# A change to a kernel

A Trainium2 kernel in raw Bass. Each change is traced through the code before it is run; then its result is given, and at the end why.

## The inputs

From the reference program:

~~~python
D_MODEL = 1024
BATCH = 1
SEQ = 512
DEPTH = 1
CONV_CH = D_MODEL // 2
CONV_WIDTH = 31
N_HEADS = 8
HEAD_DIM = 64
ATTN_WIDTH = N_HEADS * HEAD_DIM
D_FF = ((8 * D_MODEL // 3 + 255) // 256) * 256
Q_BLOCK = 128
EPS = 1e-6
COL_SIZES = (2 * CONV_CH,
             ATTN_WIDTH,
             ATTN_WIDTH,
             ATTN_WIDTH,
             N_HEADS,
             D_MODEL,
             D_MODEL)
IN_COLS = sum(COL_SIZES)
COL_SPLITS = tuple(int(s) for s in np.cumsum(COL_SIZES)[:-1])
CHUNK = 64
N_MEM = 256
MIX_WIDTH = D_MODEL
M_WIDTH = MIX_WIDTH // 2
M_HEADS = 4
M_HDIM = M_WIDTH // M_HEADS
M_CONV = 4
F_BIAS_LO = 3.0
F_BIAS_HI = 6.0
R_WIDTH = MIX_WIDTH - M_WIDTH
R_HDIM = 64
R_HEADS = R_WIDTH // R_HDIM
R_DECAY_LORA = 64
R_AAA_LORA = 64
R_GATE_LORA = 160
DECAY_SCALE = math.exp(-0.5)
X_HEADS = 4
X_HDIM = D_MODEL // X_HEADS
D_FF_2 = 2816
FFN_CONV = 3
NORM_EPS = 1e-6
GN_EPS = 64e-5
M_COLS = 4 * M_WIDTH + 2 * M_HEADS
IN_COLS_2 = M_COLS + R_COLS
def setup_inputs(seed=0):
    out = dict(first_inputs(seed))
    for name, value in second_inputs(seed + 1).items():
        if name != "x":
            out[name + "_2"] = value
    return out
def setup_inputs(seed=0):
    import zlib
    import numpy as np
    out = dict(_drawn_inputs(seed))
    spreads = {}
    factors = {'g_mix': 4.263,
     'g_conv_ln': 4.723,
     'b_conv_ln': 5.06,
     'g_q': 8.0,
     'g_k': 8.0,
     'g_ffn': 3.035,
     'norm_mix_2': 3.423,
     'm_conv_b_2': 23.921,
     'm_norm_g_2': 8.0,
     'r_a0_2': 3.574,
     'r_kk_2': 22.079,
     'r_ka_2': 2.732,
     'r_gn_g_2': 8.0,
     'r_gn_b_2': 8.0,
     'norm_x_2': 8.0,
     'norm_mem_2': 8.0,
     'norm_ffn_2': 12.408,
     'f_conv_b_2': 33.767,
     'norm_final_2': 22.146}
    for name, (base, spread) in spreads.items():
        noise = np.random.default_rng([zlib.crc32(name.encode()), seed]).standard_normal(out[name].shape)
        drawn = base * np.exp(spread * noise) if base else spread * noise
        out[name] = __import__('jax').numpy.asarray(drawn.astype(out[name].dtype))
    for name, factor in factors.items():
        out[name] = (out[name] * factor).astype(out[name].dtype)
    return out
~~~

## The kernel

This version passes the check below. Parts that the changes do not touch are left out, as marked.

~~~python
from contextlib import ExitStack
import math
import concourse.bass as bass
from concourse import mybir
F32 = mybir.dt.float32
F32R = mybir.dt.float32r
BF16 = mybir.dt.bfloat16
ALU = mybir.AluOpType
ACT = mybir.ActivationFunctionType
AX = mybir.AxisListType
P = 128
D = 1024
T = 512
# ... lines 14 to 25 left out
MH = 4
M_COLS = 4 * 512 + 2 * MH
R_COLS = 3 * 512 + 64 + 64 + 160
DECAY = math.exp(-0.5)
GN_EPS = 64e-5
CH = 64
NC = T // CH
M_TOK = 256
XH, XHD = 4, 256
TABLE_A = [("g_mix", 8), ("b_dw", 4), ("g_conv_ln", 4), ("b_conv_ln", 4), ("g_ffn", 8), ("norm_mix_2", 8),
           ("m_conv_b_2", 8), ("m_norm_g_2", 4), ("r_mu_2", 14), ("r_mu_tail", 1), ("r_w0_2", 4), ("r_a0_2", 4), ("r_kk_2", 4),
           ("r_ka_2", 4), ("r_rk_2", 4), ("r_gn_g_2", 4), ("r_gn_b_2", 4), ("norm_x_2", 8), ("norm_mem_2", 8),
           ("norm_ffn_2", 8), ("norm_final_2", 8), ("g_q", 1), ("g_k", 1)]
# ... lines 39 to 46 stand in the diff
    at = [n for n, _ in SPREADS].index(name)
    return sum(n for _, n in SPREADS[:at]) + k + 1
def pairs_of(name, k=0):
    of_pairs = [(n, c) for n, c in SPREADS if n.split()[0] in ("qk", "kk", "y")]
    at = [n for n, _ in of_pairs].index(name)
    return sum(c for _, c in of_pairs[:at]) + k + 1
class Steps:
    def __init__(self, eng, sem):
        self.eng, self.sem, self.n = eng, sem, 0
    def __call__(self, ins):
        ins.then_inc(self.sem, 1)
# ... lines 58 to 64 left out
def build(nc, d, out, stop=None):
    ctx = ExitStack()
    with ctx:
        def sb(name, shape, dt=F32, where=ctx):
            return where.enter_context(nc.sbuf_tensor(name, shape, dt))
        def sem(name):
            return ctx.enter_context(nc.semaphore(name))
# ... lines 72 to 76 left out
        ones = sb("ones", [P, P])
        halves = sb("halves", [P, P])
        upto = sb("upto", [P, P])
        before = sb("before", [P, P])
# ... lines 81 to 83 left out
        rms_inv = sb("rms_inv", [P, T])
# ... lines 85 to 94 left out
        tmp = sb("tmp", [P, 2, T])
        with ExitStack() as ph:
            glu = sb("glu", [P, 4, T + PAD], where=ph)
            conv = sb("conv", [P, 4, T], where=ph)
            qkv = sb("qkv", [P, 12, T], where=ph)
            v_tok = sb("v_tok", [P, TB, 512], where=ph)
            sig = sb("sig", [P, 16, T], where=ph)
            br_hi = sb("br_hi", [P, 4, T], F32R, where=ph)
            br_lo = sb("br_lo", [P, 4, T], F32R, where=ph)
            lf = sb("lf", [P, 4, TB, 8], where=ph)
            csum = sb("csum", [P, TB, 8], where=ph)
            neg_c = sb("neg_c", [P, T], where=ph)
            stat = sb("stat", [P, 3, 4], where=ph)
        diag = rms_inv[:, 0:2 * P].rearrange("p (a b) -> p a b", a=2)
        def score(n):
            return (conv, tmp)[n % 4 // 2][:, n % 2, :]
        with ExitStack() as ph:
            hid_hi = sb("hid_hi", [P, FT, T], F32R, where=ph)
            hid_lo = sb("hid_lo", [P, FT, T], F32R, where=ph)
# ... lines 114 to 119 stand in the diff
            flat = mix[rows, at:at + size]
            if len(dims) == 1:
                return flat
            return flat.rearrange(f"p ({' '.join(names)}) -> p {' '.join(names)}", **dict(zip(names, dims)))
        rkv = part(0, 12, T)
        lora = part(6144, 3, T)
        sw = part(7680, 4, T)
        rate = part(9728, 4, T)
        ptT = part(7680, 4, T)
        decay_e = part(9728, 2, T)
        rows_whole = part(10752, 2, T)
        rows = part(10752, 2, T, rows=slice(0, MH))
        m_qk = part(11776, 8, T)
        m_v = part(15872, 4, T)
        m_h = part(15872, 4, T)
        m_vtok = part(17920, TB, 512)
        m_o = part(19968, 4, T)
# ... lines 137 to 153 stand in the diff
        state = part(6144, 2, 4, CH)
        with ExitStack() as ph:
            q_x = sb("q_x", [P, KT, T], where=ph)
            mem_rows = sb("mem_rows", [P, 2, D], where=ph)
            memT = sb("memT", [P, KT, M_TOK], where=ph)
            mem_hi = sb("mem_hi", [P, KT, M_TOK], F32R, where=ph)
            mem_lo = sb("mem_lo", [P, KT, M_TOK], F32R, where=ph)
            kv_x = sb("kv_x", [P, 16, M_TOK], where=ph)
            v_xtok = sb("v_xtok", [P, 2, D], where=ph)
            x_s = sb("x_s", [P, 4, M_TOK], where=ph)
            x_pT = sb("x_pT", [P, 2, 2, T], where=ph)
            x_stat = sb("x_stat", [P, 3, 4], where=ph)
            x_diag = sb("x_diag", [P, 2, P], where=ph)
        with ExitStack() as ph:
            hid2_hi = sb("hid2_hi", [P, FT, T], F32R, where=ph)
            hid2_lo = sb("hid2_lo", [P, FT, T], F32R, where=ph)
            gpad = sb("gpad", [P, 2, T + 2], where=ph)
            gconv = sb("gconv", [P, 2, T], where=ph)
        with ExitStack() as ph:
            out_rows = sb("out_rows", [P, TB, D], where=ph)
            y_fin = sb("y_fin", [P, KT, T], where=ph)
        lin = ctx.enter_context(nc.psum_tensor("lin", [P, 4, T], F32))
        aux = ctx.enter_context(nc.psum_tensor("aux", [P, 4, T], F32))
# ... lines 177 to 235 left out
        inv_ready, wide_ready, pairs_ready = sem("inv_ready"), sem("wide_ready"), sem("pairs_ready")
# ... lines 237 to 259 left out
        def col(name, j):
            t, r, _ = place[name]
            return tab[:, t, r + j:r + j + 1]
# ... lines 263 to 270 left out
        def round_unit(layer, i, k):
# ... lines 272 to 284 left out
            nc.scalar.activation(w_hi[:, s, 0:n, :], w_raw[:, s, 0:n, :], ACT.Copy).then_inc(w_high, 1)
# ... lines 286 to 306 left out
        def pool_linear(layer):
            with nc.gpsimd.Fori(0, layer.bodies) as i:
                for k in range(layer.per):
                    n, s = layer.unit(k)[2], k % RING
                    nc.gpsimd.wait_ge(w_high, i * layer.per + (layer.u0 + k + 1))
                    nc.gpsimd.tensor_tensor(w_lo[:, s, 0:n, :], w_raw[:, s, 0:n, :], w_hi[:, s, 0:n, :].bitcast(F32),
                                            ALU.subtract).then_inc(w_low, 1)
# ... lines 314 to 341 left out
        def take_eight(layer):
            def take(i, s):
                slab_ready(nc.scalar, layer, 0, 0)
                nc.scalar.activation(rms_inv[0:8, :], lin[0:8, 0, :], ACT.Copy).then_inc(f_rows, 1)
# ... lines 346 to 362 left out
        def act_norm_square(m, after):
            for k in range(KT):
# ... lines 365 to 370 left out
                nc.scalar.activation(tmp[:, k % 2, :], xT[:, k, :], ACT.Square).then_inc(n_square, 1)
# ... lines 372 to 375 left out
        def act_norm_high(m):
            for k in range(KT):
                nc.scalar.wait_ge(n_scaled, KT * m + k + 1)
                nc.scalar.activation(act_hi[:, k, :], tmp[:, k % 2, :], ACT.Copy).then_inc(n_high, 1)
# ... lines 380 to 383 left out
        def token_sums(to, squares, groups=1):
# ... lines 385 to 388 left out
        def spread_tokens(to, at, blocks=TB):
# ... lines 390 to 392 left out
            last.then_inc(wide_ready, 1)
        def repeat_pair(to, at):
            nc.scalar.activation(to.rearrange("p (b g c) -> p b g c", b=TB, g=2),
                                 inv[:, at:at + 2 * TB].rearrange("p (b g) -> p b g", g=2).unsqueeze(3)
                                 .broadcast_to([P, TB, 2, CH]), ACT.Copy).then_inc(pairs_ready, 1)
        def spread_pair(to, repeated):
            for b in range(TB):
                last = nc.tensor.matmul(to[:, b * P:(b + 1) * P], repeated[:, b * P:(b + 1) * P], ident[:, :], start=True,
                                        stop=True)
            last.then_inc(wide_ready, 1)
        def pe_norm(m):
            nc.tensor.wait_ge(n_added, KT * (m + 1))
            token_sums(aux[:, 0, :], rms_inv).then_inc(n_summed, 1)
            nc.tensor.wait_ge(inv_ready, inverse_of(f"norm {m}"))
            spread_tokens(aux[:, 1, :], 0)
        def dve_norm(m, gain, step, to=None):
            v = nc.vector
            for k in range(KT):
                v.wait_ge(n_square, KT * m + k + 1)
                if k == 0:
                    v.tensor_copy(rms_inv[:, :], tmp[:, 0, :]).then_inc(n_added, 1)
                else:
                    v.wait_ge(n_added, KT * m + k)
                    v.tensor_tensor(rms_inv[:, :], rms_inv[:, :], tmp[:, k % 2, :], ALU.add).then_inc(n_added, 1)
            v.wait_ge(n_root, m + 1)
            v.reciprocal(inv[:, 0:TB], root[:, 0:TB]).then_inc(inv_ready, 1)
            v.wait_ge(wide_ready, spread_of(f"norm {m}"))
# ... lines 420 to 443 left out
        (two_in, masks_ready, r_act, r_pre, r_sig, kk_square, kk_sum, kk_floor, kk_root, z_cum, z_exp, packed, bonus_in,
         bonus_sum, bonus_done) = (sem(n) for n in (
# ... lines 446 to 455 left out
        def act_mix(act, step):
# ... lines 457 to 469 left out
            def take_qk(i, s):
                slab_ready(act, m_qk_l, i, s)
                for t in range(2):
# ... lines 473 to 475 left out
                    act.activation(pad[:, t, 3:3 + T], lin[:, 2 * s + t, :], ACT.Copy).then_inc(bank_free[s], 1)
                    if q >= 2:
                        silu(q - 2)
            def take_vo(i, s):
                slab_ready(act, m_vo_l, i, s)
                for t in range(2):
                    q = 2 * s + t
                    if i == 0:
                        act.activation(m_v[:, q, :], lin[:, q, :], ACT.Copy).then_inc(bank_free[s], 1)
                    else:
                        act.activation(m_o[:, q, :], lin[:, q, :], ACT.Sigmoid).then_inc(bank_free[s], 1)
            def take_shift(layer, i, s, t, q):
                if q >= 2:
                    act.wait_ge(r_shift, q - 1)
                act.activation(pad[:, q % 2, 3:3 + T], lin[:, 2 * s + t, :], ACT.Copy).then_inc(bank_free[s], 1)
# ... lines 491 to 510 left out
            act.activation(mg[:, 1, :, :], mg[:, 2, :, :], ACT.Ln, bias=ones[:, 0:1]).then_inc(f_ln, 1)
            for b in range(TB):
                act.wait_ge(v_turned, TB + b + 1)
                act.activation(m_vtok[:, b, :], aux[:, 2 + b % 2, :], ACT.Copy).then_inc(v_done, 1)
            act.wait_ge(em_turned, 1)
            step(act.activation(root[:, 28:44], lin[:, 3, 0:16], ACT.Exp))
            def copy_head(h):
                act.wait_ge(m_pv, TB * h + TB)
                act.activation(m_h[:, h, :], lin[:, 2 * (h % 2), :], ACT.Copy).then_inc(m_head, 1)
# ... lines 520 to 531 left out
            for h in range(MH):
# ... lines 533 to 535 left out
                act.activation(tmp[:, h % 2, :], m_h[:, h, :], ACT.Square).then_inc(gn_square, 1)
            act.wait_ge(gn_var, MH)
            act.activation(root[:, 44:60], lin[:, 3, 0:16], ACT.Sqrt, scale=1.0 / P, bias=eps_col[:, 0:1])\
               .then_inc(gn_root, 1)
            act.wait_ge(gn_var, MH)
            act.activation(tmp[64:128, 0, :], lora[0:64, 0, :], ACT.Copy, scale=0.0)
            act.activation(tmp[0:64, 1, :], lora[0:64, 0, :], ACT.Copy, scale=0.0)
            act.activation(tmp[64:128, 1, :], lora[64:128, 0, :], ACT.Copy)
            act.activation(tmp[0:64, 0, :], lora[0:64, 0, :], ACT.Tanh).then_inc(r_act, 1)
            act.activation(lora[:, 1:3, :], lora[:, 1:3, :], ACT.Sigmoid).then_inc(r_act, 1)
            for q in range(8):
                act.wait_ge(r_pre, q + 1)
                act.activation((sw, rate)[q % 2][:, q // 2, :], aux[:, q % 4, :], ACT.Sigmoid,
                               bias=col(("r_w0_2", "r_a0_2")[q % 2], q // 2)).then_inc(r_sig, 1)
            for p in range(4):
                if p < 2:
                    act.wait_ge(r_pre, 7 + p)
                else:
                    act.wait_ge(kk_sum, p - 1)
                act.activation(tmp[:, p % 2, :], rkv[:, 4 + p, :], ACT.Square, scale=col("r_kk_2", p))\
# ... lines 556 to 577 stand in the diff
                        act.activation(BKt[:, pl, 4 * b:4 * b + 4, :],
                                       aux[:, 2 * (pl % 2) + b, :].rearrange("p (c n) -> p c n", n=P), ACT.Copy)\
                           .then_inc(bt_done, 1)
                for pl in range(2):
                    act.wait_ge(x_first, 2 * half + pl + 1)
                    act.activation(X[pl][half64], (aux, lin)[pl][half64, 2:4, :].rearrange("p a (u n) -> p (a u) n", n=CH),
                                   ACT.Copy).then_inc(x_copied, 1)
                for pl in range(2):
                    for b in range(2):
                        n = 4 * half + 2 * pl + b
                        act.wait_ge(uv_turned, n + 1)
                        act.activation(UV[64:128, 4 * b:4 * b + 4, 2 * pl:2 * pl + 2, :],
                                       aux[64:128, 2 * pl + b, :].rearrange("p (c g n) -> p c g n", c=4, g=2), ACT.Copy)\
# ... lines 591 to 599 stand in the diff
                    act.activation(y_sb[:, pl, :], lin[:, pl, :], ACT.Copy).then_inc(y_copied, 1)
                for pl in range(2):
                    p = 2 * half + pl
                    act.wait_ge(y_centered, p + 1)
                    act.activation(tmp[:, pl, :], y_sb[:, pl, :], ACT.Square).then_inc(y_square, 1)
                act.wait_ge(y_var, 2 * half + 2)
                act.activation(root[:, 44:60], aux[:, 1, 0:16], ACT.Sqrt, scale=1.0 / CH, bias=eps_col[:, 1:2])\
                   .then_inc(y_root, 1)
                act.wait_ge(inv_ready, inverse_of(f"y {half}"))
                for pl in range(2):
                    repeat_pair(tmp[:, pl, :], 44 + 8 * pl)
# ... lines 611 to 615 left out
            act.activation(root[:, 8:10], aux[:, 2, 0:2], ACT.Sqrt, scale=1.0 / D, bias=eps_col[:, 0:1])\
               .then_inc(mem_root, 1)
            act_linear(mix_out_l, unroll=True)
        def pe_mix(pe):
# ... lines 620 to 651 left out
            def weigh(n):
# ... lines 653 to 656 left out
                to = lin[:, 2 * (h % 2), j * P:T]
# ... lines 658 to 682 left out
            pe.wait_ge(inv_ready, inverse_of("m"))
            for h in range(MH + 1):
# ... lines 685 to 688 left out
                if h:
# ... lines 690 to 692 left out
                    pe.matmul(aux[:, 2 + (h - 1) % 2, :], ones[:, :], m_h[:, h - 1, :], start=True, stop=True)\
                      .then_inc(gn_mean, 1)
            for h in range(MH):
                pe.wait_ge(gn_square, h + 1)
                token_sums(lin[:, 3, TB * h:TB * (h + 1)], tmp[:, h % 2, :]).then_inc(gn_var, 1)
            pe.wait_ge(inv_ready, inverse_of("gn"))
            for h in range(MH):
# ... lines 700 to 702 left out
            pe.wait_ge(gn_done, MH)
            pe.wait_ge(r_act, 2)
            for q in range(8):
                if q >= 4:
                    pe.wait_ge(r_sig, q - 3)
                pe.matmul(aux[:, q % 4, :], up_w[:, q // 2 * P:(q // 2 + 1) * P], tmp[:, q % 2, :], start=True,
                          stop=True).then_inc(r_pre, 1)
            pe.wait_ge(r_sig, 8)
# ... lines 711 to 729 stand in the diff
                                                BK[:, pl, 4 * b + c, :, :].rearrange("p a b -> p (a b)"), ident[:, :])
                        last.then_inc(bt_turned, 1)
                for pl in range(2):
                    if pl:
                        pe.wait_ge(g_masked, 4 * (2 * half + 1))
                    for b in range(2):
                        for c in range(4):
                            for hh in range(2):
# ... lines 738 to 744 stand in the diff
                bank = (aux, lin)
                pe.wait_ge(bt_done, 4 * (half + 1))
                def units(pl, first, lhs, rhs):
                    for u in range(16):
                        last = pe.matmul(bank[pl][half64, first + u // 8, u % 8 * CH:(u % 8 + 1) * CH], lhs(u), rhs(u),
                                         start=True, stop=True)
# ... lines 751 to 755 left out
                for m in range(5):
                    for pl in range(2):
# ... lines 758 to 763 left out
                        units(pl, 0, lambda u: G[:, pl, u // NC, u % NC, CH:2 * CH], lambda u: X[pl][:, u, :])\
# ... lines 765 to 780 left out
                for c in range(NC):
                    n = NC * half + c
                    s_now = state[:, c % 2, :, :]
                    if c:
                        pe.wait_ge(s_new, (NC + 1) * half + c + 1)
                    else:
                        pe.wait_ge(s_new, (NC + 1) * half + 1)
# ... lines 788 to 794 stand in the diff
                    for g in range(4):
                        pl, hh = g // 2, g % 2
                        last = pe.matmul(aux[half64, 1, g * CH:(g + 1) * CH], G[:, pl, hh, c, CH:2 * CH],
                                         w_sb(half)[:, g, :], start=True, stop=True)
                    last.then_inc(u_sum, 1)
                    pe.wait_ge(u_taken, n + 1)
                    for g in range(4):
                        last = pe.matmul(aux[:, 2, g * CH:(g + 1) * CH], BKt[:, g // 2, c, :], UV[:, c, g, :],
                                         start=True, stop=True)
                    last.then_inc(s_sum, 1)
# ... lines 805 to 813 stand in the diff
                    pe.wait_ge(y_copied, p + 1)
                    if pl:
                        pe.wait_ge(y_centered, p)
                    pe.matmul(aux[:, 0, :], halves[:, :], y_sb[:, pl, :], start=True, stop=True).then_inc(y_mean, 1)
                for pl in range(2):
                    p = 2 * half + pl
                    pe.wait_ge(y_square, p + 1)
                    token_sums(aux[:, 1, 8 * pl:8 * pl + 8], tmp[:, pl, :], 2).then_inc(y_var, 1)
# ... lines 822 to 825 left out
                for pl in range(2):
                    pe.wait_ge(pairs_ready, pairs_of(f"y {half}", pl))
                    spread_pair(aux[:, pl, :], tmp[:, pl, :])
# ... lines 829 to 832 left out
        def pool_masks(pool, step):
# ... lines 834 to 837 left out
            for r in (0, 64):
                rws = slice(r, r + 64)
                pool.tensor_copy(g_mask[rws, 0:CH], upto[rws, r:r + CH])
                step(pool.tensor_copy(g_mask[rws, CH:2 * CH], before[rws, r:r + CH]))
            for m in range(6):
# ... lines 843 to 851 left out
                                        pattern=[[-2 * b, n], [0, b]], channel_multiplier=1))
                ins = pool.affine_select(out=cols, in_=cols, compare_op=ALU.is_ge, fill=0.0, base=first + b - 1,
                                         pattern=[[2 * b, n], [0, b]], channel_multiplier=-1)
                step(ins)
            pool.nop().then_inc(masks_ready, 1)
# ... lines 857 to 863 stand in the diff
                slab_ready(dve, m_qk_l, q // 4, q // 2 % 2)
                tile_taken(dve, m_qk_l, q // 4, q // 2 % 2, q % 2)
                for j in range(4):
                    tap = tab[:, 2, 8 * j + q:8 * j + q + 1]
                    if j == 0:
                        step(dve.tensor_scalar(m_qk[:, q, :], pad[:, q % 2, 0:T], tap, col("m_conv_b_2", q), ALU.mult,
                                               ALU.add))
                    else:
                        ins = dve.scalar_tensor_tensor(m_qk[:, q, :], pad[:, q % 2, j:j + T], tap, m_qk[:, q, :],
                                                       ALU.mult, ALU.add)
                        if j < 3:
                            step(ins)
                ins.then_inc(m_conv, 1)
            for q in range(15):
# ... lines 878 to 881 left out
                to = rkv[:, q, :] if q < 12 else lora[:, q - 12, :]
# ... lines 883 to 887 left out
            dve.tensor_tensor(mg[:, 0, :, :], aux[:, 1, 0:32].rearrange("p (b h) -> p b h", h=8),
                              f_bias[:, 1:2, :].broadcast_to([P, TB, 8]), ALU.add).then_inc(f_biased, 1)
# ... lines 890 to 894 left out
            dve.tensor_tensor(mg[:, 4, :, 0:MH], mg[:, 0, :, 0:MH], b_sum, ALU.subtract).then_inc(u_ready, 1)
            dve.tensor_copy(mg[:, 4, :, MH:2 * MH], b_sum).then_inc(u_ready, 1)
# ... lines 897 to 914 left out
            dve.reciprocal(inv[:, 12:28], root[:, 12:28]).then_inc(inv_ready, 1)
            dve.wait_ge(m_head, MH)
            for h in range(MH + 1):
                if h < MH:
                    dve.wait_ge(wide_ready, spread_of("m", h))
                    dve.tensor_tensor(m_h[:, h, :], aux[:, h % 2, :], m_h[:, h, :], ALU.mult).then_inc(m_normed, 1)
                if h:
                    dve.wait_ge(gn_mean, h)
                    dve.scalar_tensor_tensor(m_h[:, h - 1, :], aux[:, 2 + (h - 1) % 2, :], -1.0 / P, m_h[:, h - 1, :],
                                             ALU.mult, ALU.add).then_inc(gn_centered, 1)
            dve.wait_ge(gn_centered, MH)
            for h in range(MH):
                ins = dve.scalar_tensor_tensor(m_o[:, h, :], m_h[:, h, :], col("m_norm_g_2", h), m_o[:, h, :], ALU.mult,
                                               ALU.mult)
            step(ins)
            dve.wait_ge(gn_root, 1)
            dve.reciprocal(inv[:, 44:60], root[:, 44:60]).then_inc(inv_ready, 1)
            for h in range(MH):
                dve.wait_ge(wide_ready, spread_of("gn", h))
# ... lines 934 to 936 left out
                dve.tensor_tensor(act_lo[:, h, :], m_o[:, h, :], act_hi[:, h, :].bitcast(F32), ALU.subtract)\
                   .then_inc(mix_ready, 1)
            dve.wait_ge(r_sig, 8)
            dve.wait_ge(masks_ready, 1)
            dve.wait_ge(kk_sum, 4)
# ... lines 942 to 979 stand in the diff
                            dve.wait_ge(g_built, 4 * (2 * half + pl) + 2 * b + hh + 1)
                            dve.tensor_tensor(G[:, pl, hh, 4 * b:4 * b + 4, :],
                                              lin[:, 2 * hh + b, :].rearrange("p (c n) -> p c n", n=P),
                                              g_mask.unsqueeze(1).broadcast_to([P, 4, P]), ALU.mult)\
                               .then_inc(g_masked, 1)
                dve.wait_ge(g_masked, 8 * (half + 1))
                wide = lambda ap: ap.unsqueeze(1).broadcast_to([CH, 16, CH])
                for pl in range(2):
                    lbt = G[half64, pl, :, :, CH:2 * CH].rearrange("p a c n -> p (a c) n")
                    step(dve.tensor_tensor(XT[pl][half64], lbt, wide(level[:, 0, :]), ALU.mult))
                    dve.tensor_tensor(XT[pl][half64], wide(ident[half64, 0:CH]), XT[pl][half64], ALU.subtract).then_inc(xt_first, 1)
                bank = (aux, lin)
                banks = lambda pl, a: bank[pl][half64, a:a + 2, :].rearrange("p a (u n) -> p (a u) n", n=CH)
                for m in range(5):
                    for pl in range(2):
                        n = (5 * half + m) * 2 + pl
                        dve.wait_ge(iv_y, n + 1)
                        dve.tensor_tensor(T1(half, pl)[half64], banks(pl, 0), wide(level[:, m + 1, :]), ALU.mult)\
                           .then_inc(iv_t, 1)
                    for pl in range(2):
                        n = (5 * half + m) * 2 + pl
                        if m < 4:
                            dve.wait_ge(iv_x, (4 * half + m) * 2 + pl + 1)
                            dve.tensor_tensor(X[pl][half64], X[pl][half64], banks(pl, 2), ALU.subtract).then_inc(iv_xd, 1)
                        dve.wait_ge(iv_xt, n + 1)
                        if m < 4:
                            dve.tensor_tensor(XT[pl][half64], XT[pl][half64], banks(pl, 0), ALU.subtract).then_inc(iv_xtd, 1)
                        else:
                            lbt = G[half64, pl, :, :, CH:2 * CH].rearrange("p a c n -> p (a c) n")
                            dve.tensor_tensor(lbt, banks(pl, 0), XT[pl][half64], ALU.subtract).then_inc(iv_xtd, 1)
                dve.wait_ge(iv_xtd, 10 * (half + 1))
                dve.memset(w_sb(half)[64:128], 0.0)
                dve.memset(UV[0:64, :, :, :], 0.0).then_inc(uv_zero, 1)
# ... lines 1013 to 1021 stand in the diff
                    nxt = state[:, (c + 1) % 2, :, :]
                    step(dve.tensor_tensor(nxt, state[:, c % 2, :, :],
                                           aux[:, 2, 0:256].rearrange("p (g n) -> p g n", n=CH), ALU.add))
# ... lines 1025 to 1030 stand in the diff
                    dve.scalar_tensor_tensor(y_sb[:, pl, :], aux[:, 0, :], -1.0 / CH, y_sb[:, pl, :], ALU.mult, ALU.add)\
                       .then_inc(y_centered, 1)
                dve.wait_ge(y_root, half + 1)
                dve.reciprocal(inv[:, 44:60], root[:, 44:60]).then_inc(inv_ready, 1)
                for pl in range(2):
                    p = 2 * half + pl
                    y = y_sb[:, pl, :]
                    dve.wait_ge(wide_ready, spread_of(f"y {half}", pl))
                    step(dve.scalar_tensor_tensor(y, y, col("r_gn_g_2", p), aux[:, pl, :], ALU.mult, ALU.mult))
                    step(dve.scalar_tensor_tensor(y, y, col("r_gn_b_2", p), rkv[:, p, :], ALU.add, ALU.add))
# ... lines 1041 to 1043 left out
                    dve.tensor_tensor(act_lo[:, 4 + p, :], y, act_hi[:, 4 + p, :].bitcast(F32), ALU.subtract)\
# ... lines 1045 to 1054 left out
        def act_rest(act, step):
# ... lines 1056 to 1082 left out
            for n in range(XSTEPS):
# ... lines 1084 to 1086 left out
                step(act.activation(x_s[:, n % 4, :], aux[:, n % 2, 0:M_TOK], ACT.Exp, bias=x_stat[:, 1, n % 4:n % 4 + 1],
                                    scale=XHD ** -0.5, accum_out=x_stat[:, 2, n % 4:n % 4 + 1]))
# ... lines 1089 to 1096 left out
            def take_up(i, s):
                if s == 0:
                    slab_ready(act, up_l, i, 0)
                    for t in range(2):
                        tile_taken(act, up_l, i - 1, 1, t)
                        act.activation(gpad[:, t, 2:2 + T], lin[:, t, :], ACT.Copy).then_inc(bank_free[0], 1)
# ... lines 1103 to 1110 left out
            for n in range(0, 8, 2):
                act.wait_ge(y_turned, n + 1)
                act.activation(out_rows[:, n % 4, n // 4 * 512:(n // 4 + 1) * 512], (lin, aux)[n // 4][:, n % 4, :],
                               ACT.Copy).then_inc(rows_act, 1)
        def pe_mem(pe):
# ... lines 1116 to 1124 left out
            token_sums(aux[:, 2, :], rms_inv[:, 0:M_TOK]).then_inc(mem_summed, 1)
            pe.wait_ge(inv_ready, inverse_of("mem"))
# ... lines 1127 to 1191 left out
        def dve_mem(dve, step):
# ... lines 1193 to 1207 left out
            dve.reciprocal(inv[:, 8:10], root[:, 8:10]).then_inc(inv_ready, 1)
            dve.wait_ge(wide_ready, spread_of("mem"))
# ... lines 1210 to 1215 left out
        def dve_rest(dve, step):
# ... lines 1217 to 1246 left out
            with dve.Fori(0, up_l.bodies) as i:
                step.enter(i, 6)
                for t in range(2):
# ... lines 1250 to 1254 left out
                    dve.scalar_tensor_tensor(gconv[:, t, :], gpad[:, t, 2:2 + T], tap(2), gconv[:, t, :], ALU.mult,
                                             ALU.add).then_inc(f_conv, 1)
                for t in range(2):
# ... lines 1258 to 1264 left out
                    dve.tensor_tensor(hid2_lo[:, bass.ds(at, 1), :], gconv[:, t:t + 1, :],
                                      hid2_hi[:, bass.ds(at, 1), :].bitcast(F32), ALU.subtract).then_inc(hid_ready, 1)
# ... lines 1267 to 1340 left out
        def _(act):
# ... lines 1342 to 1365 left out
            act.activation(tab[:, :, :], aux[:, 2, 0:3 * P], ACT.Copy).then_inc(tab_ready, 1)
# ... lines 1367 to 1369 left out
            def take_glu(i, s):
                if s == 1:
                    for t in range(2):
# ... lines 1373 to 1375 left out
                        act.activation(tmp[:, t, :], lin[:, 2 + t, :], ACT.Sigmoid).then_inc(bank_free[1], 1)
# ... lines 1377 to 1398 left out
            act.activation(lf[:, 1, :, :], lf[:, 2, :, :], ACT.Ln, bias=ones[:, 0:1]).then_inc(f_ln, 1)
# ... lines 1400 to 1402 left out
            def take_v(b):
                act.wait_ge(v_turned, b + 1)
                act.activation(v_tok[:, b, :], aux[:, 2 + b % 2, :], ACT.Copy).then_inc(v_done, 1)
# ... lines 1406 to 1412 left out
            for t in range(4):
                act.wait_ge(ln_scaled, t + 1)
                act.activation(conv[:, t, :], conv[:, t, :], ACT.Silu, bias=col("b_conv_ln", t)).then_inc(ln_silu, 1)
            act_linear(conv_out_l)
            act.wait_ge(inv_ready, inverse_of("qk"))
            for t in range(8):
                if t >= 2:
                    act.wait_ge(wide_ready, spread_of("qk", t - 2))
# ... lines 1421 to 1429 left out
            def head_high(h):
                act.wait_ge(o_ready, h + 1)
                r = slice(64 * (h % 2), 64 * (h % 2) + 64)
                act.activation(br_hi[r, h // 2, :], lin[r, 2 + h % 2, :], ACT.Copy).then_inc(o_high, 1)
            for n in range(HEADS * TB):
                h, i = n // TB, n % TB
                if i == 0:
# ... lines 1437 to 1439 left out
                    act.activation(conv[:, 2 + h % 2, :], lin[:, h % 2, :], ACT.Copy).then_inc(cb_copied, 1)
# ... lines 1441 to 1469 left out
        def _(pe):
# ... lines 1471 to 1514 left out
            pe.wait_ge(inv_ready, inverse_of("ln"))
# ... lines 1516 to 1528 left out
            for t in range(8):
                if t >= 2:
                    pe.wait_ge(qk_done, t - 1)
                pe.wait_ge(pairs_ready, pairs_of("qk", t))
# ... lines 1533 to 1589 left out
        def _(dve):
# ... lines 1591 to 1605 left out
            for j in range(CONV_W):
                for t in range(4):
# ... lines 1608 to 1611 left out
                    else:
                        dve.wait_ge(conv_step, 4 * (j - 1) + t + 1)
                        dve.scalar_tensor_tensor(conv[:, t, :], glu[:, t, j:j + T], tap, conv[:, t, :], ALU.mult,
                                                 ALU.add).then_inc(conv_step, 1)
            dve.wait_ge(qk_root, 1)
            dve.reciprocal(inv[:, 12:76], root[:, 12:76]).then_inc(inv_ready, 1)
            dve.wait_ge(f_logits, 1)
            dve.wait_ge(small_in, 32)
            dve.tensor_tensor(lf[:, 0, :, :], aux[:, 1, 0:32].rearrange("p (b h) -> p b h", h=8),
                                   f_bias[:, 0:1, :].broadcast_to([P, TB, 8]), ALU.add).then_inc(f_biased, 1)
# ... lines 1622 to 1629 left out
            dve.reciprocal(inv[:, 4:4 + TB], root[:, 4:4 + TB]).then_inc(inv_ready, 1)
            dve.wait_ge(wide_ready, spread_of("ln"))
# ... lines 1632 to 1649 left out
            for t in range(8):
                dve.wait_ge(wide_ready, spread_of("qk", t))
# ... lines 1652 to 1654 left out
                else:
                    gain, wide = col("g_k", 0), aux[:, 2 + t % 2, :]
                    for rws, to in ((slice(64, P), t + 4), (slice(0, 64), t)):
                        ins = dve.scalar_tensor_tensor(qkv[rws, to, :], qkv[rws, t, :], gain[rws], wide[rws], ALU.mult,
                                                       ALU.mult)
                    ins.then_inc(qk_done, 1)
# ... lines 1661 to 1667 left out
            def head_out(h):
                r = slice(64 * (h % 2), 64 * (h % 2) + 64)
                dve.wait_ge(o_high, h + 1)
                dve.tensor_tensor(br_lo[r, h // 2, :], lin[r, 2 + h % 2, :], br_hi[r, h // 2, :].bitcast(F32),
                                  ALU.subtract).then_inc(o_done, 1)
            for n in range(HEADS * TB):
# ... lines 1674 to 1679 left out
                dve.scalar_tensor_tensor(score(n)[:, 0:m], aux[:, n % 2, 0:m], csum[:, i, h:h + 1],
                                         conv[:, 2 + h % 2, 0:m], ALU.add, ALU.add).then_inc(s_taken, 1)
# ... lines 1682 to 1707 left out
            with dve.Fori(0, ffn_in_l.bodies) as i:
                step.enter(i, 2)
                for t in range(2):
# ... lines 1711 to 1718 left out
                    dve.tensor_tensor(hid_lo[:, bass.ds(at, 1), :], ffn_tmp[:, 2 + t:3 + t, :],
                                      hid_hi[:, bass.ds(at, 1), :].bitcast(F32), ALU.subtract).then_inc(hid_ready, 1)
# ... lines 1721 to 1743 left out
~~~

## The check

Each version is built for the chip and then run in the instruction-level simulator with its race detector on. The run must end, and the outputs must be finite and agree with the reference within bounds. A version can fail by a data race, a semaphore race, a deadlock, NaN or inf, wrong values, a read of memory that it has not written, or a refusal by the build. The simulator fills memory that was never written with NaN and refuses most reads of bytes that still belong to an earlier tile.

## Change 1, to the kernel above

~~~diff
--- before.py
+++ after.py
@@ -39,8 +39,8 @@
 TABLE_B = [("w_dw", 124)]
 TABLE_C = [("m_conv_w_2", 32), ("f_conv_w_2", 66), ("f_conv_b_2", 22)]
 INVERSES = ["norm 0", "qk", "ln", "norm 1", "norm 2", "m", "gn", "kk", "y 0", "y 1", "mem", "norm 3", "norm 4", "norm 5"]
-SPREADS = [("norm 0", 1), ("ln", 1), ("qk", 8), ("norm 1", 1), ("norm 2", 1), ("m", MH), ("gn", MH), ("kk 0", 2), ("y 0", 2),
-           ("kk 1", 2), ("y 1", 2), ("mem", 1), ("norm 3", 1), ("norm 4", 1), ("norm 5", 1)]
+SPREADS = [("norm 0", 1), ("ln", 1), ("qk", 8), ("norm 1", 1), ("norm 2", 1), ("m", MH), ("gn", MH), ("kk 0", 2), ("kk 1", 2),
+           ("y 0", 2), ("y 1", 2), ("mem", 1), ("norm 3", 1), ("norm 4", 1), ("norm 5", 1)]
 def inverse_of(name):
     return INVERSES.index(name) + 1
 def spread_of(name, k=0):
@@ -114,6 +114,7 @@
             ffn_tmp = sb("ffn_tmp", [P, 4, T], where=ph)
         with ExitStack() as ph:
             mix = sb("mix", [P, 25632], where=ph)
+            end_decays = sb("end_decays", [P, 2, NC, 4], where=ph)
         def part(at, *dims, rows=slice(0, P)):
             size = math.prod(dims)
             names = "abcde"[:len(dims)]
@@ -137,17 +138,16 @@
         pad = part(22016, 2, T + 4)
         up_w = part(23048, 512)
         mg = part(23560, 5, TB, 8)
-        RK = part(11776, 2, NC, 2, CH)
+        def RK(half, pl):
+            return part((11776 + 1024 * pl, (7680, 9728)[pl])[half], NC, 2, CH)
         BKt = part(13824, 2, NC, P)
         BK = part(15872, 2, NC, 2, CH)
         UV = part(17920, NC, 4, CH)
         G = part(19968, 2, 2, NC, P)
-        work = part(19968, 8, T)
         half64 = slice(0, CH)
         X = [part(15872 + 1024 * p, 16, CH) for p in range(2)]
         XT = [part(17920 + 1024 * p, 16, CH) for p in range(2)]
         y_sb = part(11776, 2, T)
-        end_decay = part(24064, NC, 4)
         g_mask = part(24096, P)
         level = part(24224, 6, CH, rows=half64)
         up_g = part(24608, 2, 512)
@@ -556,22 +556,20 @@
                    .then_inc(kk_square, 1)
             act.wait_ge(kk_floor, 1)
             act.activation(root[:, 12:44], root[:, 12:44], ACT.Sqrt).then_inc(kk_root, 1)
+            def prepare_act(p):
+                if p == 0:
+                    act.wait_ge(inv_ready, inverse_of("kk"))
+                else:
+                    act.wait_ge(wide_ready, spread_of(f"kk {(p - 1) // 2}", (p - 1) % 2))
+                repeat_pair(tmp[:, 0, :], 12 + 8 * p)
+                if p:
+                    act.wait_ge(packed, p)
+                act.wait_ge(z_cum, p + 1)
+                step(act.activation(rms_inv[:, :], sw[:, p, :], ACT.Exp, scale=DECAY))
+                act.activation(sw[:, p, :], sw[:, p, :], ACT.Exp, scale=-DECAY).then_inc(z_exp, 1)
+            prepare_act(0)
+            prepare_act(1)
             for half in range(2):
-                for pl in range(2):
-                    p = 2 * half + pl
-                    if p == 0:
-                        act.wait_ge(inv_ready, inverse_of("kk"))
-                    if pl:
-                        act.wait_ge(wide_ready, spread_of(f"kk {half}", 0))
-                    if p == 2:
-                        act.wait_ge(wide_ready, spread_of("y 0", 1))
-                    repeat_pair(tmp[:, 0, :], 12 + 8 * p)
-                    if p:
-                        act.wait_ge(packed, p)
-                    act.wait_ge(z_cum, p + 1)
-                    act.activation(work[:, 2, :], work[:, 0, :], ACT.Exp, scale=-DECAY).then_inc(z_exp, 1)
-                    act.activation(work[:, 3, :], work[:, 0, :], ACT.Exp, scale=DECAY).then_inc(z_exp, 1)
-                    act.activation(work[:, 1, :], work[:, 1, :], ACT.Exp, scale=-DECAY).then_inc(z_exp, 1)
                 for pl in range(2):
                     for b in range(2):
                         act.wait_ge(bt_turned, 4 * half + 2 * pl + b + 1)
@@ -591,9 +589,14 @@
                            .then_inc(uv_done, 1)
                 for c in range(NC):
                     n = NC * half + c
+                    act.wait_ge(w_sum, n + 1)
+                    act.activation(w_sb(half)[half64], aux[half64, 0, 0:256].rearrange("p (g n) -> p g n", n=CH), ACT.Copy)\
+                       .then_inc(w_taken, 1)
                     act.wait_ge(u_sum, n + 1)
                     act.activation(UV[0:64, c, :, :], aux[0:64, 1, 0:256].rearrange("p (g n) -> p g n", n=CH), ACT.Copy)\
                        .then_inc(u_taken, 1)
+                    if half == 0 and c in (1, 4):
+                        prepare_act(2 + c // 4)
                 for pl in range(2):
                     p = 2 * half + pl
                     act.wait_ge(y_sum, NC * (half + 1))
@@ -711,19 +714,25 @@
             for p in range(4):
                 pe.wait_ge(kk_square, p + 1)
                 token_sums(aux[:, 1, 8 * p:8 * p + 8], tmp[:, p % 2, :], 2).then_inc(kk_sum, 1)
+            def spread_kk(p):
+                pe.wait_ge(pairs_ready, pairs_of(f"kk {p // 2}", p % 2))
+                if p:
+                    pe.wait_ge(packed, p)
+                spread_pair(aux[:, 3, :], tmp[:, 0, :])
+            def sum_bonus(p):
+                pe.wait_ge(bonus_in, p + 1)
+                if p:
+                    pe.wait_ge(bonus_done, p)
+                pe.matmul(lin[:, 2, :], halves[:, :], RK(p // 2, p % 2)[:, :, 0, :], start=True, stop=True)\
+                  .then_inc(bonus_sum, 1)
+            for p in range(2):
+                spread_kk(p)
+                sum_bonus(p)
             for half in range(2):
                 for pl in range(2):
-                    p = 2 * half + pl
-                    pe.wait_ge(pairs_ready, pairs_of(f"kk {half}", pl))
-                    if p == 2:
+                    pe.wait_ge(bonus_done, 2 * half + 2)
+                    if half:
                         pe.wait_ge(mix_ready, 6)
-                    if pl:
-                        pe.wait_ge(packed, p)
-                    spread_pair(aux[:, 0, :], tmp[:, 0, :])
-                    pe.wait_ge(bonus_in, p + 1)
-                    pe.matmul(aux[:, 1, :], halves[:, :], tmp[:, 1, :], start=True, stop=True).then_inc(bonus_sum, 1)
-                for pl in range(2):
-                    pe.wait_ge(bonus_done, 2 * half + 2)
                     for b in range(2):
                         for c in range(4):
                             last = pe.transpose(aux[:, 2 * pl + b, c * P:(c + 1) * P],
@@ -738,7 +747,7 @@
                                 rws = slice(64 * hh, 64 * hh + 64)
                                 last = pe.matmul(lin[:, 2 * hh + b, c * P:(c + 1) * P],
                                                  BK[rws, pl, 4 * b + c, :, :].rearrange("p a b -> p (a b)"),
-                                                 RK[rws, pl, 4 * b + c, :, :].rearrange("p a b -> p (a b)"),
+                                                 RK(half, pl)[rws, 4 * b + c, :, :].rearrange("p a b -> p (a b)"),
                                                  start=True, stop=True)
                                 if c == 3:
                                     last.then_inc(g_built, 1)
@@ -788,7 +797,7 @@
                     for g in range(4):
                         pl, hh = g // 2, g % 2
                         to = aux[half64, 0, g * CH:(g + 1) * CH]
-                        pe.matmul(to, RK[:, pl, c, 1, :], s_now[:, g, :], start=True, stop=False)
+                        pe.matmul(to, RK(half, pl)[:, c, 1, :], s_now[:, g, :], start=True, stop=False)
                         last = pe.matmul(to, G[:, pl, hh, c, CH:2 * CH], UV[:, c, g, :], start=False, stop=True)
                     last.then_inc(w_sum, 1)
                     pe.wait_ge(w_taken, n + 1)
@@ -805,9 +814,13 @@
                     for g in range(4):
                         pl, hh = g // 2, g % 2
                         to = lin[64 * hh:64 * hh + 64, pl, c * CH:(c + 1) * CH]
-                        pe.matmul(to, s_now[:, g, :], RK[:, pl, c, 0, :], start=True, stop=False)
+                        pe.matmul(to, s_now[:, g, :], RK(half, pl)[:, c, 0, :], start=True, stop=False)
                         last = pe.matmul(to, UV[:, c, g, :], G[:, pl, hh, c, 0:CH], start=False, stop=True)
                     last.then_inc(y_sum, 1)
+                    if half == 0 and c in (1, 4):
+                        spread_kk(2 + c // 4)
+                    if half == 0 and c in (3, 6):
+                        sum_bonus(2 + c // 6)
                 pe.wait_ge(s_new, (NC + 1) * (half + 1))
                 for pl in range(2):
                     p = 2 * half + pl
@@ -857,7 +870,7 @@
         def T1(half, pl):
             return part((7680, 9728)[pl] + 1024 * half, 16, CH)
         def w_sb(half):
-            return part(7680 + 1024 * half, 4, CH)
+            return tmp[:, 1, 0:4 * CH].rearrange("p (g n) -> p g n", n=CH)
         def dve_mix(dve, step):
             dve_norm(2, "norm_mix_2", step)
             for q in range(8):
@@ -942,38 +955,49 @@
             dve.tensor_scalar(root[:, 12:44], aux[:, 1, 0:32], 1e-24, None, ALU.max).then_inc(kk_floor, 1)
             dve.wait_ge(kk_root, 1)
             dve.reciprocal(inv[:, 12:44], root[:, 12:44]).then_inc(inv_ready, 1)
+            step(dve.memset(end_decays[:, :, :, :], 0.0))
+            chunks = lambda ap: ap.rearrange("p (c n) -> p c n", n=CH)
+            def sum_decay(p):
+                for c in range(NC):
+                    cs = slice(c * CH, (c + 1) * CH)
+                    ins = dve.tensor_tensor_scan(sw[:, p, cs], ones[:, 0:CH], sw[:, p, cs], 0.0, ALU.mult, ALU.add)
+                ins.then_inc(z_cum, 1)
+            def make_kk(p):
+                half, pl = p // 2, p % 2
+                r, k = rkv[:, p, :], rkv[:, 4 + p, :]
+                kk, b, t = RK(half, pl)[:, :, 1, :], BK[:, pl, :, 0, :], BK[:, pl, :, 1, :]
+                if half:
+                    dve.wait_ge(y_sum, 1)
+                step(dve.tensor_scalar(t, chunks(rate[:, p, :]), -1.0, col("r_ka_2", p), ALU.add, ALU.mult))
+                dve.wait_ge(wide_ready, spread_of(f"kk {half}", pl))
+                step(dve.scalar_tensor_tensor(kk, chunks(k), col("r_kk_2", p), chunks(aux[:, 3, :]), ALU.mult, ALU.mult))
+                dve.tensor_tensor(b, kk, chunks(rate[:, p, :]), ALU.mult)
+                step(dve.scalar_tensor_tensor(chunks(k), t, 1.0, chunks(k), ALU.add, ALU.mult))
+                dve.scalar_tensor_tensor(RK(half, pl)[:, :, 0, :], chunks(r), col("r_rk_2", p), chunks(k), ALU.mult,
+                                         ALU.mult).then_inc(bonus_in, 1)
+            def pack(p):
+                half, pl = p // 2, p % 2
+                r, k, v = rkv[:, p, :], rkv[:, 4 + p, :], rkv[:, 8 + p, :]
+                dve.wait_ge(z_exp, p + 1)
+                dve.wait_ge(bonus_in, p + 1)
+                fall, rise = chunks(sw[:, p, :]), chunks(rms_inv[:, :])
+                dve.tensor_tensor(BK[:, pl, :, 0, :], BK[:, pl, :, 0, :], rise, ALU.mult)
+                dve.tensor_tensor(BK[:, pl, :, 1, :], chunks(k), rise, ALU.mult)
+                kk = RK(half, pl)[:, :, 1, 1:CH]
+                dve.tensor_tensor(kk, kk, fall[:, :, 0:CH - 1], ALU.mult)
+                for hh in range(2):
+                    rws = slice(64 * hh, 64 * hh + 64)
+                    dve.tensor_copy(end_decays[rws, half, :, 2 * pl + hh], fall[rws, :, CH - 1])
+                dve.wait_ge(bonus_sum, p + 1)
+                dve.tensor_tensor(RK(half, pl)[:, :, 0, :], chunks(r), fall, ALU.mult).then_inc(packed, 1)
+                dve.wait_ge(packed, p + 1)
+                dve.tensor_tensor(r, lin[:, 2, :], v, ALU.mult).then_inc(bonus_done, 1)
+            for p in range(2):
+                sum_decay(p)
+                make_kk(p)
+                pack(p)
             for half in range(2):
-                step(dve.memset(end_decay, 0.0))
-                for pl in range(2):
-                    p = 2 * half + pl
-                    r, k, v = rkv[:, p, :], rkv[:, 4 + p, :], rkv[:, 8 + p, :]
-                    chunks = lambda ap: ap.rearrange("p (c n) -> p c n", n=CH)
-                    if p:
-                        dve.wait_ge(z_exp, 3 * p)
-                    for c in range(NC):
-                        cs = slice(c * CH, (c + 1) * CH)
-                        ins = dve.tensor_tensor_scan(work[:, 0, cs], ones[:, 0:CH], sw[:, p, cs], 0.0, ALU.mult, ALU.add)
-                    step(ins)
-                    dve.tensor_tensor(work[:, 1, :], work[:, 0, :], sw[:, p, :], ALU.subtract).then_inc(z_cum, 1)
-                    dve.wait_ge(wide_ready, spread_of(f"kk {half}", pl))
-                    step(dve.scalar_tensor_tensor(work[:, 4, :], k, col("r_kk_2", p), aux[:, 0, :], ALU.mult, ALU.mult))
-                    step(dve.tensor_scalar(work[:, 5, :], rate[:, p, :], -1.0, col("r_ka_2", p), ALU.add, ALU.mult))
-                    step(dve.scalar_tensor_tensor(k, work[:, 5, :], 1.0, k, ALU.add, ALU.mult))
-                    dve.scalar_tensor_tensor(tmp[:, 1, :], r, col("r_rk_2", p), k, ALU.mult, ALU.mult)\
-                       .then_inc(bonus_in, 1)
-                    step(dve.tensor_tensor(work[:, 5, :], work[:, 4, :], rate[:, p, :], ALU.mult))
-                    dve.wait_ge(z_exp, 3 * p + 3)
-                    dve.tensor_tensor(RK[:, pl, :, 0, :], chunks(r), chunks(work[:, 2, :]), ALU.mult)
-                    dve.tensor_tensor(RK[:, pl, :, 1, :], chunks(work[:, 4, :]), chunks(work[:, 1, :]), ALU.mult)
-                    dve.tensor_tensor(BK[:, pl, :, 0, :], chunks(work[:, 5, :]), chunks(work[:, 3, :]), ALU.mult)
-                    dve.tensor_tensor(BK[:, pl, :, 1, :], chunks(k), chunks(work[:, 3, :]), ALU.mult)
-                    for hh in range(2):
-                        rws = slice(64 * hh, 64 * hh + 64)
-                        ins = dve.tensor_copy(end_decay[rws, :, 2 * pl + hh], chunks(work[rws, 2, :])[:, :, CH - 1])
-                    ins.then_inc(packed, 1)
-                    dve.wait_ge(packed, p + 1)
-                    dve.wait_ge(bonus_sum, p + 1)
-                    dve.tensor_tensor(r, aux[:, 1, :], v, ALU.mult).then_inc(bonus_done, 1)
+                end_decay = end_decays[:, half, :, :]
                 for pl in range(2):
                     for b in range(2):
                         for hh in range(2):
@@ -1013,9 +1037,6 @@
                 dve.memset(state[:, 0, :, :], 0.0).then_inc(s_new, 1)
                 for c in range(NC):
                     n = NC * half + c
-                    dve.wait_ge(w_sum, n + 1)
-                    dve.tensor_copy(w_sb(half)[half64], aux[half64, 0, 0:256].rearrange("p (g n) -> p g n", n=CH))\
-                       .then_inc(w_taken, 1)
                     dve.wait_ge(s_sum, n + 1)
                     if c:
                         dve.wait_ge(y_sum, n)
@@ -1025,6 +1046,12 @@
                     dve.tensor_tensor(nxt, nxt, end_decay[:, c, :].unsqueeze(2).broadcast_to([P, 4, CH]), ALU.mult)\
                        .then_inc(s_new, 1)
                     dve.wait_ge(s_new, (NC + 1) * half + c + 2)
+                    if half == 0 and c in (0, 3):
+                        sum_decay(2 + c // 3)
+                    if half == 0 and c in (2, 5):
+                        make_kk(2 + c // 5)
+                    if half == 0 and c in (3, 6):
+                        pack(2 + c // 6)
                 for pl in range(2):
                     p = 2 * half + pl
                     dve.wait_ge(y_mean, p + 1)
~~~

### Trace

1. Hunks in order.
- `SPREADS`: "kk 1" moves before "y 0"; counts for `wide_ready`, and `pairs_of` for `pairs_ready`.
- New SBUF `end_decays` [128,2,8,4], 256 B per partition; `end_decay` at 24064 and `work` (19968, 8·T) go.
- `RK(half, pl)`: half 0 at 11776 and 12800; half 1 at 7680 (pl 0) and 9728 (pl 1).
- Scalar: `prepare_act(p)`, called for 0 and 1 up front, for 2 and 3 at c=1 and 4 of half 0. The `w_sb` copy moves to Scalar.
- Tensor: `spread_kk` into aux bank 3, `sum_bonus` into lin bank 2; p=2,3 at c=1,4 and 3,6.
- `w_sb` moves to `tmp[:, 1, 0:256]`.
- Vector: `sum_decay`, `make_kk`, `pack`; p=2,3 at c=0,3 / 2,5 / 3,6.

2. Spread counts. Before the kk entries: 1+1+8+1+1+4+4 = 20. New values: kk 0 = 21, 22; kk 1 = 23, 24; y 0 = 25, 26; y 1 = 27, 28. Tensor order: `spread_kk(0)`, (1), (2) at c=1, (3) at c=4, then y 0. This matches. `pairs_of`: qk 1..8, kk 0 = 9, 10, kk 1 = 11, 12, y 0 = 13, 14. Scalar repeats p=0..3, then y 0. Matches.

3. Layout. `sw` 7680..9727 has tile p at 7680+512p; `rate` 9728..11775 likewise. An RK tile is 8·2·64 = 1024 words. `RK(1,0)` = 7680..8703 covers `sw` tiles 0 and 1; `RK(1,1)` = 9728..10751 covers `rate` tiles 0 and 1. Those are spent after pack 1, while tiles 2 and 3 stay live. But `T1(half, pl)` is (7680, 9728)[pl] + 1024·half, so T1(0,0) = 7680..8703 and T1(0,1) = 9728..10751: also tiles 0 and 1, used in half 0's inversion before the c loop. T1(1,·) = 8704..9727 and 10752..11775: tiles 2 and 3, used in half 1 after pack 3. That fits. The old `w_sb(half)` at 7680+1024·half would have met RK(1,0), hence its move to `tmp`.

4. Does half 0's T1 disturb sw tiles 2, 3? 8704..9727 lies outside. `state` is at 6144..6655: part(6144, 2, 4, 64) is 512 words, over `lora` tile 0, spent. `rows_whole` at 10752 is over rate tiles 2 and 3 but belongs to the earlier M part.

5. BK conflict. `BK` = 15872..17919, `X` = 15872 and 16896, the same bytes. `UV` = 17920..19967 = `XT`. `make_kk(2)` at c=2 writes BK pl 0 at 15872..16895, which is X[0] on partitions 0-63. X is final only as the operand of the m loop; after m=4 the result goes to `lbt` in G. Every X read in Tensor precedes iv_xt/iv_y signals that Vector waited for before c=0. X is used in `units(pl, 0, G, X)` signalling iv_y presumably, and Vector waits `iv_y`, `iv_xt` for m=4. BK's other half-0 reads are the transposes (`bt_turned`) and the G matmuls, finished before `g_built`, for which Vector waited through `g_masked`. The transposes precede the G matmuls in Tensor's program order, which completes in order. That closes.

6. `make_kk(2)`: `if half: dve.wait_ge(y_sum, 1)`. RK(1,0) at 7680 overwrites T1(0,0), read by Tensor in the inversion, before y_sum reaches 1. Good. `t` is BK[:,0,:,1,:]. Who wrote `rate` tile 2? Sigmoids awaited through `r_sig` 8. `make_kk(3)` writes RK(1,1) at 9728..10751, which is rate tiles 0,1 / T1(0,1). Rate tile 3 = 11264..11775 stays clear.

7. Does half-1 RK survive half 1? T1(1,·) is clear. RK(1,·) words 7680..8703 and 9728..10751 are untouched by `part` users printed. `ptT` 7680 and `decay_e` 9728 belong to the M part. `y_sb` = part(11776, 2, T) = 11776..12799 = RK(0,0)'s bytes. In half 0, y_sb is written by Scalar after `y_sum` NC, when RK(0,0) reads are over. Good.

8. Make/pack for p=0, 1. `sum_decay(p)` scans sw in place: same-address stream, each chunk from 0.0, increments z_cum on the last instruction. Scalar's `prepare_act(p)` waits z_cum p+1, then exp(+) into rms_inv and exp(−) in place. Earlier chunk scans are ordered before the last by queue FIFO; the old code had the same form of `step(ins)` on the last only. Semantics: a = cumulative; fall = exp(−DECAY·cum), rise = exp(DECAY·cum). Old kk factor exp(−DECAY·(cum−sw)) equals fall shifted by one, with position 0 equal to 1: `kk[:, :, 1:CH] *= fall[:, :, 0:CH-1]`. RK(half,pl)[:, :, 1, 1:CH] gives [P, 8, 63]; fall[:, :, 0:63] gives [P, 8, 63]. Correct.

9. k: t = (rate−1)·ka; k = (t+1)·k, after kk read raw k. Old order matches. b = kk·rate. Is kk then t overwritten? `t` is read by the k update, then BK slot 1 is rewritten by pack. b reads kk unmodified by fall, as in the old code. The step after `kk` orders b and k. The k update is stepped, so the bonus reads the new k. b carries no increment; pack reads b after waiting `bonus_in`, a later Vector increment in a strict FIFO queue.

10. Bonus: RK slot 0 = r·rk·k, [P, 8, 64] strided. `sum_bonus` streams `RK(..)[:, :, 0, :]` as 512 columns into lin[:, 2, :]; the destination is [P, 512] against a [P, 8, 64] operand. Sizes match; the existing kernel uses flat out against 2-D rhs elsewhere only after rearrange. Total 512 columns in bank 2, legal as an access pattern. Then pack waits `bonus_sum` and overwrites slot 0 with r·fall. `r = lin bank 2 · v` waits `packed` p+1, so r was read already.

11. rms_inv reuse: `prepare_act(1)` waits `packed` 1 before overwriting rms_inv. Pack's rise reads and fall reads precede `packed` in FIFO. The `repeat_pair(tmp[:, 0])` of p=1 comes before that wait, after `wide_ready` 21, so Tensor has read tmp 0. For p=0 `wait inv_ready kk`, which follows kk_sum 4, so tmp readers are done. `diag` over rms_inv belongs to the first block's attention and its last use is earlier; gn spreads use `spread_tokens`, whose lines (390-392) are left out. Does the y 0 spread use it? It uses `repeat_pair`/`spread_pair`, no diag.

12. `tmp` slot 1 for w_sb. Old bonus_in used tmp slot 1; that is gone. Writers of tmp[:, 1] near: `dve.memset(w_sb(half)[64:128], 0.0)` after `iv_xtd` 10(half+1). Prior readers of tmp slot 1 in half 0: the kk Square of p=3, read by Tensor before kk_sum 4, awaited. In half 1: Scalar's `repeat_pair(tmp[:, 1, :])` for y 0, read by `spread_pair` before wide_ready 26, awaited by Vector for y. Good. Partitions 64-127 of tmp slot 1 stay zero through half 0, since `prepare_act` uses slot 0 only. In the y phase the slot is overwritten by Square; memset repeats in half 1.

13. The `w_taken` chain: Scalar waits w_sum n+1, copies aux bank 0 partitions 0-63. w_sb memset is on partitions 64-127, ordered to Tensor by `uv_zero`, presumably awaited in lines left out (765-780). Scalar's write at c against Tensor's read of w_sb at c−1: Scalar waited u_sum n already. Good. Scalar's first write against old tmp readers in half 0: kk_sum 4, reached through inv_ready. In half 1: the first w_sum follows y 0's Tensor reads in FIFO order.

14. Bank conflicts in the c loop. Banks used: aux 0 (w), aux 1 (u), aux 2 (s), lin 0/1 (y); the kk spread takes aux 3 and the bonus lin 2. At c=1, does aux 3 have other users? Scalar's uv copy of `aux[64:128, 2*pl+b]` used bank 3; `uv_done` presumably awaited by Tensor before the c loop (left out). Inversion reads of aux 2:4 by Vector and Scalar are done. lin 2 was read by X copies and inversion: done. Good. At the start, `spread_kk(0)` writes aux 3, last read by r_sig sigmoids (q=7), Tensor waited r_sig 8. lin bank 2: last read in `copy_head` for h odd, `m_head` long awaited. lin bank 3 held gn sums, not bank 2.

15. After p=1, transposes write aux 2·pl+b: bank 3 is read by make_kk(1) before `bonus_done` 2, awaited. For half 1: `bonus_done` 4 and mix_ready 6 are awaited. G matmuls into lin 2 follow `bonus_done`, so pack's lin 2 read is over. `G` in half 0 is written by Vector itself after pack; it covers 19968..24063, and m_o, `work` were there; also `pad`, `up_w`: Tensor's r_pre use of up_w ends before r_sig 8. G bytes over `mg` (23560..23719) are dead as before.

16. Deadlock trace in the loop, half 0. Vector c=0: waits s_sum 1, state, then `sum_decay(2)` → z_cum 3. Scalar c=1: w, u copies, then `prepare_act(2)`: wide_ready spread kk 0,1 = 22 (done), packed 2, z_cum 3: fine. Tensor c=1: u, s_sum, y, `spread_kk(2)` waits pairs_ready 11, from Scalar after u_taken 2, which Tensor has caused. Vector c=2: waits s_sum 3, y_sum, then `make_kk(2)`: wide_ready 23 from Tensor c=1. Fine. Tensor c=3: after y, `sum_bonus(2)` waits bonus_in 3 from Vector c=2, which needs s_sum 3: fine; bonus_done 2. Vector c=3: waits s_sum 4 (before sum_bonus in Tensor), emits s_new, `sum_decay(3)`, `pack(2)` waits z_exp 3 (Scalar c=1) and bonus_sum 3 from Tensor c=3, and the y matmuls before it wait for nothing from Vector c=3. Tensor c=4: `spread_kk(3)`: pairs_ready 12, packed 3. Scalar c=4: `prepare_act(3)`: wide_ready 23, packed 3, z_cum 4: all from Vector c=3. c=5 make_kk(3): wide_ready 24. c=6: sum_bonus(3), pack(3): z_exp 4, bonus_sum 4. No cycle.

17. Races in the loop. `tmp[:, 0]` rewritten by prepare_act(3) after wide_ready 23. For prepare_act(2), 22. aux 3 rewritten by spread_kk(3) after `packed` 3, past make_kk(2). `sum_decay(3)` against Scalar's exp: different sw tiles. `make_kk(2)` writes RK(1,0) = 7680..8703, sw tiles 0,1: Scalar's exps there finished before pack. `pack` writes r = rkv tile 2: not read by half 0. BK pl 1 written at c=5: X[1] = 16896..17919, spent.

18. Same-engine ordering inside pack. `tensor_tensor(BK slot 0, BK slot 0, rise)` reads b written two instructions before, guarded by `bonus_in`. `kk` in place reads kk, stepped. BK slot 1's `t` read by the k update was stepped. `dve.tensor_tensor(RK slot 0)` follows `bonus_sum`. G-building waits on `bonus_done` 2, which follows `packed`, so all pack writes are complete. `make_kk(1)` starts while pack(0)'s last multiply is open: it writes `rkv` 0, disjoint. End decay for half 0 is read by Vector after many waits; memset is stepped. `tensor_copy` to end_decays at partitions 64-127 uses same-partition rows. The two-SBUF-input operands all start at partition 0.

19. Numerical range: `rise` = exp(DECAY·cum), max exp(0.6065·64) = e^38.8, the same as the old `work[:, 3]`. Zero fill of end_decays off-head rows keeps the old scheme. `Exp` on `sw` in place is elementwise, same address.

20. z_cum and z_exp. z_exp now rises once per p, waits p+1. rms_inv exp is `step`ped, meaning Scalar's step sem; whether `step` waits lies in lines 58-64, left out. If not waited, z_exp on the following same-queue ACTIVATE completes later in strict FIFO, so rise is covered. The sw in-place write after reading by the prior instruction is ordered by `step`, if that waits. `step` inside `act_mix` exists as an argument.

21. `w_sb` readers: `w_sb(half)[:, g, :]` with tmp's rearrange, 256 words, shape [P, 4, 64]. `T1` and `w_sb` are defined before use at run time; `act_mix` calls `w_sb` only when invoked. Space: `end_decays` adds 256 B in its phase, but `mix` is 102,528 B and the total cannot be formed.

22. Forecast: the counts, banks and overlapping bytes close. The riskiest access is `make_kk(2)` writing RK(1,0) over T1(0,0) and BK over X[0] while half 0's chain runs; `dve.wait_ge(y_sum, 1)` and the m=4 waits `iv_xt` close it. Remaining doubt lies in left-out Tensor lines (uv_done, uv_zero waits) and space. A pass is expected.

Verdict before the run: it passes the check (chance of passing: 77 in 100).

### Result

The version passed the check.

## Why change 1 passed

A near version deadlocked:

~~~text
DeadlockException: Deadlock detected!
simulate(): machine quiescent with 14 timeline(s) still parked — deadlock:
  Core 0: PE waits for ACT, ACT waits for PE.
  The program has branches, so an instruction said to be still to come may never run.
  Core 0: PE is stuck at I-7288 (EventSemaphore, just before kernel.py:400): pairs_ready (Sem127) is 11 and must be >= 13. ACT I-2791 (Activation, kernel.py:395) would add 1, but comes 6 instructions after I-2779, where ACT is stuck; 4 more instructions would add to it.
  Core 0:
~~~

From that version to this one:

~~~diff
--- before.py
+++ after.py
@@ -40,6 +40,6 @@
 TABLE_C = [("m_conv_w_2", 32), ("f_conv_w_2", 66), ("f_conv_b_2", 22)]
 INVERSES = ["norm 0", "qk", "ln", "norm 1", "norm 2", "m", "gn", "kk", "y 0", "y 1", "mem", "norm 3", "norm 4", "norm 5"]
-SPREADS = [("norm 0", 1), ("ln", 1), ("qk", 8), ("norm 1", 1), ("norm 2", 1), ("m", MH), ("gn", MH), ("kk 0", 2), ("y 0", 2),
-           ("kk 1", 2), ("y 1", 2), ("mem", 1), ("norm 3", 1), ("norm 4", 1), ("norm 5", 1)]
+SPREADS = [("norm 0", 1), ("ln", 1), ("qk", 8), ("norm 1", 1), ("norm 2", 1), ("m", MH), ("gn", MH), ("kk 0", 2), ("kk 1", 2),
+           ("y 0", 2), ("y 1", 2), ("mem", 1), ("norm 3", 1), ("norm 4", 1), ("norm 5", 1)]
 def inverse_of(name):
     return INVERSES.index(name) + 1
~~~

The easiest place to break is the naming of counts. `pairs_of` and `spread_of` turn a place in `SPREADS` into a count, so the list must follow the order in which Scalar issues the repeats (`pairs_ready`) and Tensor the spreads (`wide_ready`). The change moves the pairs of p=2 and 3 into the chunk loop of half 0 (`if half == 0 and c in (1, 4): spread_kk(2 + c // 4)`), ahead of y 0. With "kk 1" placed before "y 0", `spread_kk(2)` waits for `pairs_ready` 11, and p=0, 1, 2 have raised it to 9, 10, 11.

The near version keeps "y 0" ahead of "kk 1", which makes the same wait 13. Its message says exactly that: `pairs_ready` is 11 and must be >= 13. Scalar has done its third kk repeat and waits for Tensor, likely at the copy after `w_sum` of c=2. Six copies (c=2, 3, 4, two each), that one the first, come before the repeat of `prepare_act(3)`, so the repeat is the sixth after it, which fits "6 instructions after". Tensor is parked in c=1, so neither moves. The rule comes from the code and the message.

`wide_ready` has the same dependence: `make_kk(2)` would have asked for 25 where Tensor's third kk spread gives 23 (not run). In this version all later waits follow the issue order.

On a chip. No chip run of this version is shown, and a pass in the simulator leaves that open.

The trace in hindsight. The forecast was right. Step 2 decided it, with 23, 24 and 11, 12 for "kk 1", and step 16 walked the crossing waits. A false clause, in step 16: "wide_ready 23, packed 3, z_cum 4: all from Vector c=3"; `packed` 3 and `z_cum` 4 are Vector's, but `wide_ready` 23 comes from Tensor's `spread_kk(2)` at c=1. The conclusion of no cycle stands. Step 18's "two instructions before" is also short: the k update and the bonus product stand between, so b is three before for p=0, 1 and further back for p=2, 3; the `bonus_in` guard holds all the same. Step 22 names the overlap of `make_kk(2)` as the riskiest access; the near run shows the count order was the sharper edge. Steps 11, 13, 14, 20 and 21 leaned on left-out lines (the gn spread, `uv_zero`, `uv_done`, `step`, the space total); the pass settles these for the simulator.

To carry over. When a change moves work past other work that shares a counting semaphore, recompute every count derived from an order table and compare it with the new issue order on the engine that increments.
